# A change to a kernel

A Trainium2 kernel in Tile. Each change is traced through the code before it is run; then its result is given, and at the end why.

## The inputs

From the reference program:

~~~python
D_MODEL = 1024
BATCH = 1
SEQ = 256
DEPTH = 2
HEAD_DIM = 64
D_MIX = D_MODEL
POOL_WIDTH = D_MIX // 4
POOL_WINDOWS = (2, 4, 8, 16)
POOL_GROUP = POOL_WIDTH // len(POOL_WINDOWS)
MOBA_WIDTH = D_MIX // 4
MOBA_HEADS = MOBA_WIDTH // HEAD_DIM
MOBA_BLOCK = 256
MOBA_TOPK = 3
MOBA_QCHUNK = 32
DIL_WIDTH = D_MIX // 4
DIL_HEADS = DIL_WIDTH // HEAD_DIM
DILATIONS = ((128, 1), (512, 4), (2048, 16))
CONV_WIDTH = D_MIX - POOL_WIDTH - MOBA_WIDTH - DIL_WIDTH
CONV_KERNEL = 31
ROPE_THETA = 500000.0
ROPE_DIMS = HEAD_DIM // 4
D_FF = 2816
RMS_EPS = 1e-6
LN_EPS = 1e-5
NEG_INF = -1e30
OFF_POOL = 0
OFF_MOBA = OFF_POOL + POOL_WIDTH
OFF_DIL = OFF_MOBA + 3 * MOBA_WIDTH
OFF_CONV = OFF_DIL + 3 * DIL_WIDTH
D_IN = OFF_CONV + 2 * CONV_WIDTH
GRID_W = 64
CTX_LEN = 256
EPS = 1e-6
NEG_INF_2 = -1e30
MIX_WIDTH = D_MODEL
A_GROUPS = 4
A_CHUNK = 128
A_WIDTH = MIX_WIDTH // 2
A_GDIM = A_WIDTH // A_GROUPS
B_HEADS = 8
B_WIDTH = MIX_WIDTH - A_WIDTH
B_HDIM = B_WIDTH // B_HEADS
def setup_inputs(seed=0):
    out = dict(first_inputs(seed))
    for name, value in second_inputs(seed + 1).items():
        if name != "x":
            out[name + "_2"] = value
    return out
def setup_inputs(seed=0):
    import zlib
    import numpy as np
    out = dict(_drawn_inputs(seed))
    spreads = {}
    factors = {'conv_b': 6.396,
     'conv_ln_b': 8.0,
     'a_b_s_2': 3.235,
     'a_v_g_2': 5.624,
     'b_rpb_2': 6.343,
     'c_q_g_2': 8.0,
     'c_k_g_2': 8.0,
     'conv_b_2': 5.417}
    for name, (base, spread) in spreads.items():
        noise = np.random.default_rng([zlib.crc32(name.encode()), seed]).standard_normal(out[name].shape)
        drawn = base * np.exp(spread * noise) if base else spread * noise
        out[name] = __import__('jax').numpy.asarray(drawn.astype(out[name].dtype))
    for name, factor in factors.items():
        out[name] = (out[name] * factor).astype(out[name].dtype)
    return out
~~~

## The kernel

This version passes the check below. Parts that the changes do not touch are left out, as marked.

~~~python
import math
from contextlib import ExitStack
import numpy as np
import concourse.bass as bass
import concourse.tile as tile
from concourse import mybir
F32 = mybir.dt.float32
F32R = mybir.dt.float32r
I32 = mybir.dt.int32
AF = mybir.ActivationFunctionType
ALU = mybir.AluOpType
AX = mybir.AxisListType
PSUM = bass.MemoryType.PSUM
NOSYNC = mybir.DependencyInfo(mybir.DependencyClass.NoSync, mybir.DependencyReason.DATA)
D, DFF, S = 1024, 2816, 256
KD, KF = D // 128, DFF // 128
NEG = -1e30
NPOOL, PRB = 8, 3
NMM, NSP, NPY = 2, 3, 1
NHOLD = 2
HK, KM = 1, 1
KN = 20
EM = 6
RA, RB = 0.45, 2.4
SCALE = 0.125
RSQRT = (0.27405939, -4.24202642, 5.26542766, -0.903489949, 1.70681203)
TWO_PI = 2.0 * math.pi
def _const_tables():
    col = {}
    parts = []
    def put(name, arr):
        arr = np.asarray(arr, np.float32).reshape(128, -1)
        o = sum(p.shape[1] for p in parts)
        col[name] = (o, o + arr.shape[1])
        parts.append(arr)
# ... lines 36 to 39 left out
    dm = np.where(cnt > 0, np.log(np.maximum(cnt, 1).astype(np.float64)), NEG)
    for name, m in (("causal", cm), ("dil", dm)):
        put(name, np.concatenate([m[:128, :128], m[128:, :256]], axis=1))
    wnd = np.array([[2, 4], [8, 16]])
# ... lines 44 to 55 left out
def _rpb_index():
    q, k = np.arange(256)[:, None], np.arange(256)[None, :]
    r, qc, kr, kc = q // 64, q % 64, k // 64, k % 64
    c0 = np.clip(qc - 8, 0, 48)
    inside = (kc >= c0) & (kc < c0 + 16)
    idx = (kr - r + 7) * 31 + (kc - qc + 15)
    return np.where(inside, idx, 15 * 31)
def _cols(v):
    v = np.asarray(v)
    return np.ascontiguousarray(v.reshape(-1, 128).T)
def _fm(w, n0, n1):
    w = np.asarray(w)[:, n0:n1]
    return w.reshape(-1, 128, (n1 - n0) // 256, 256).transpose(2, 1, 0, 3)
def _tm(w, n0, n1, width=512):
    w = np.asarray(w)[:, n0:n1]
    return w.reshape(-1, 128, (n1 - n0) // width, width).transpose(2, 1, 0, 3)
_QKV = ((256, 768), (1024, 1536), (768, 1024), (1536, 1792))
def _layout(inputs):
# ... lines 74 to 94 left out
    def put(name, arr):
        o = sum(p.shape[1] for p in parts)
        col[name] = (o, o + arr.shape[1])
        parts.append(arr)
    for n in ("ffn1_norm", "mix_norm", "ffn2_norm", "pool_scale", "conv_w", "conv_b", "conv_ln_g",
              "conv_ln_b", "a_v_g_2", "conv_w_2", "conv_b_2", "norm_g_2", "c_2", "c_ctx_2", "b_ada_2"):
        put(n, _cols(x[n]))
# ... lines 102 to 109 left out
_PLAIN = ["final_norm", "w_ada_2", "b_ada_2", "norm_g_2", "a_b_s_2", "c_q_g_2", "c_k_g_2"]
def build(tc, a, out, col, ccol, stop=99):
    nc = tc.nc
    V, A, P, T = nc.vector, nc.scalar, nc.gpsimd, nc.tensor
    with ExitStack() as ctx:
        _build(ctx, tc, nc, V, A, P, T, a, out, col, ccol, stop)
def _build(ctx, tc, nc, V, A, P, T, a, out, col, ccol, stop):
    def pool(name, bufs, space=None, stack=None, side=None):
        kw = dict(space=space) if space is not None else {}
        if side is not None:
            kw["side"] = side
        return (stack or ctx).enter_context(tc.tile_pool(name=name, bufs=bufs, reuse_waits="tile", **kw))
# ... lines 122 to 129 left out
    xs = res.tile([128, 2, D], F32, name="xs")
    xc = res.tile([128, 2, D], F32, name="xc")
    cst = const.tile([128, a["consts"].shape[1]], F32, name="cst")
    par = const.tile([128, a["params"].shape[1]], F32, name="par")
# ... lines 134 to 139 left out
    junk = res.tile([128, 512], F32, name="junk")
    xT = [res.tile([128, KD, 512], F32R, name=n) for n in ("xTh", "xTl")]
    def C(name):
        lo, hi = ccol[name]
        return cst[:, lo:hi]
    def pcol(name, i):
        lo, _ = col[name]
        return par[:, lo + i:lo + i + 1]
# ... lines 148 to 151 left out
    def load_w(src, split=2):
        srcs = src if isinstance(src, list) else [src]
        k, n = sum(x.shape[1] for x in srcs), srcs[0].shape[2]
        raw = wraw.tile([128, 2048], F32, name="raw")[:, :k * n].rearrange("p (k n) -> p k n", n=n)
        k0 = 0
        for x in srcs:
            nc.sync.dma_start(raw[:, k0:k0 + x.shape[1]], x)
            k0 += x.shape[1]
        hi = whi.tile([128, 2048], F32R, name="hi")[:, :k * n].rearrange("p (k n) -> p k n", n=n)
        lo = wlo.tile([128, 2048], F32R, name="lo")[:, :k * n].rearrange("p (k n) -> p k n", n=n)
        step = -(-k // split)
        behind = hold.pop(0) if hold else ()
        for k0 in range(0, k, step):
            s = slice(k0, min(k, k0 + step))
            f = A.activation(hi[:, s], raw[:, s], AF.Copy)
            e = V.tensor_tensor(lo[:, s], raw[:, s], hi[:, s].bitcast(F32), op=ALU.subtract)
            for x, y in zip((f, e), behind):
                after(x, y)
        last_lo[:] = [e]
        return hi, lo
    def mm3(ps, l, r, li, ri, start, stop):
        lh, ll = l[0][li], l[1][li]
        rh, rl = r[0][ri], r[1][ri]
        f = T.matmul(ps, lh, rh, start=start, stop=False, skip_group_check=True)
        T.matmul(ps, lh, rl, start=False, stop=False, skip_group_check=True)
        e = T.matmul(ps, ll, rh, start=False, stop=stop, skip_group_check=True)
        return f, e
    def after(first, last):
        tc.add_manual_dep(first.ins, last.ins.name, NOSYNC, reason="groups of one bank in turn")
    def split(hi, lo, src, scale=None):
        return (A.activation(hi, src, AF.Copy),
                V.tensor_tensor(lo, src, hi.bitcast(F32), op=ALU.subtract))
    def rsqrt(v, n, root=1.0):
        y, t, u, w = (small.tile([128, n], F32, name=f"rs{i}", tag=f"rs{i}_{n}") for i in range(4))
# ... lines 186 to 192 left out
        V.scalar_tensor_tensor(u, t, RSQRT[1], t, op0=ALU.add, op1=ALU.mult)
        V.scalar_tensor_tensor(w, t, RSQRT[3], t, op0=ALU.add, op1=ALU.mult)
        V.scalar_tensor_tensor(u, u, RSQRT[2], y, op0=ALU.add, op1=ALU.mult)
        last_rsqrt[:] = [V.scalar_tensor_tensor(w, w, RSQRT[4], u, op0=ALU.add, op1=ALU.mult)]
        return w
    def rstd(ssum, n, count, eps):
        v = small.tile([128, n], F32, name="rv", tag=f"rv{n}")
        V.tensor_scalar(v, ssum, count * eps, None, op0=ALU.add)
        return rsqrt(v, n, math.sqrt(count))
    def sumsq(tts):
        ss = small.tile([128, 4, 2], F32, name="ss")
        for tt in tts:
            for h in range(2):
                A.activation(junk, xs[:, tt, h * 512:(h + 1) * 512], AF.Square,
                             accum_out=ss[:, tt, h:h + 1])
        return ss
    def rms_cols(ss, t0, nt):
        v = small.tile([128, nt], F32, name="ssv", tag=f"ssv{nt}")
        V.scalar_tensor_tensor(v, ss[:, t0:t0 + nt, 0], D * 1e-6, ss[:, t0:t0 + nt, 1],
                               op0=ALU.add, op1=ALU.add)
        return rsqrt(v, nt, math.sqrt(D))
    class Norm1:
        def __init__(self, gname, l):
            self.gain, self.l = gname, l
            self.ss, self.done = None, 0
        def half(self):
            h, self.done = self.done, self.done + 1
            if h == 0:
                self.ss = small.tile([128, 2, 2], F32, name="ssp")
# ... lines 222 to 224 left out
            for k in range(4 * h, 4 * h + 4, 2):
                ps = tp.tile([128, 2, 256], F32, name="xtp", tag="tp")
# ... lines 227 to 230 left out
                for kk in range(2):
                    g = pcol(self.gain, self.l * KD + k + kk)
                    hi, lo = xT[0][:, k + kk, :256], xT[1][:, k + kk, :256]
                    A.activation(hi, ps[:, kk], AF.Copy, scale=g)
                    V.scalar_tensor_tensor(lo, ps[:, kk], g, hi.bitcast(F32),
                                           op0=ALU.mult, op1=ALU.subtract)
        def finish(self):
            while self.done < 2:
                self.half()
            r = rms_cols(self.ss, 0, 2)
            pr = tp.tile([128, 256], F32, name="prb", tag="tp")
            for tt in range(2):
                T.matmul(pr[:, tt * 128:(tt + 1) * 128], r[:, tt:tt + 1].to_broadcast([128, 128]), ident,
                         start=True, stop=True)
            rb = pn.tile([128, 256], F32, name="rb", tag="dg")
            A.activation(rb, pr, AF.Copy)
            return r, rb
    def fm_pair(mm, w, mcols, n, name):
        ps = mm.tile([128, 2, n], F32, name=name, tag="mm")
        last = None
        for j in range(2):
            for k in range(KD):
                f, e = mm3(ps[:, j], w, xT, (slice(None), k, slice(j * 128, (j + 1) * 128)),
                           (slice(None), k, slice(0, n)), k == 0, k == KD - 1)
                if k == 0 and last is not None:
                    after(f, last)
            last = e
        return ps
    def ffn1(norm, nxt, wg, wu, wd, l, after_mixer, nside=0, early=None, between=None):
        with ExitStack() as st:
            work = pool("fwork", 2, stack=st, side="right")
            hp = pool("fh", 1, stack=st, side="right")
            banks = [pool(n, b, PSUM, st) for n, b in (("fa", 2), ("fb", 4))]
# ... lines 264 to 266 left out
            rh = small.tile([128, 2], F32, name="rh")
            V.tensor_scalar(rh, r, 0.5, None, op0=ALU.mult)
            hT = [hp.tile([128, KF, 256], F32R, name=n) for n in ("hTh", "hTl")]
            for m in range(0, KF, 2):
# ... lines 271 to 276 left out
                g = work.tile([128, 2, 256], F32, name="g")
                V.tensor_tensor(g, pg, rb[:, None, :].to_broadcast([128, 2, 256]), op=ALU.mult)
                A.activation(g, g, AF.Silu)
                h = work.tile([128, 2, 256], F32, name="h")
# ... lines 281 to 285 left out
            for half in range(2):
                bank = banks[half == (nxt is None)]
                py = [bank.tile([128, 512], F32, name="py", tag="mm") for _ in range(2)]
# ... lines 289 to 303 left out
    def rope_tables():
        with ExitStack() as st:
            w = pool("rwork", 1, stack=st)
            pi = w.tile([128, 2], I32, name="pi")
            nc.sync.dma_start(pi, a["pos"])
            pf = w.tile([128, 2], F32, name="pf")
            V.tensor_copy(pf, pi)
            ang = w.tile([128, 2, 8], F32, name="ang")
            for tt in range(2):
                V.tensor_scalar(ang[:, tt], C("inv"), pf[:, tt:tt + 1], None, op0=ALU.mult)
            kk = w.tile([128, 2, 8], F32, name="kk")
            big = 12582912.0
            V.tensor_scalar(kk, ang, 1.0 / TWO_PI, big, op0=ALU.mult, op1=ALU.add)
            V.tensor_scalar(kk, kk, big, None, op0=ALU.subtract)
            rem, left = TWO_PI, []
            for bits in (6, 14, 22):
# ... lines 320 to 330 left out
    def bc_mid(ap, n):
        return ap[:, None, :].to_broadcast([128, n, ap.shape[-1]])
    def mixer1(norm, nxt, l):
        w_fm, w_tm, w_out = a["w_in_fm"][l], a["w_in_tm"][l], a["w_out"][l]
        with ExitStack() as st:
            work = pool("mwork", 2, stack=st)
            keep = pool("mkeep", 1, stack=st)
            ta = pool("mta", 2, PSUM, st)
            mm = pool("mmm", 4, PSUM, st)
# ... lines 340 to 346 left out
            ga = pn.tile([128, 2, 256], F32, name="ga", tag="xv", bufs=3)
            V.tensor_tensor(ga, pa, rb2, op=ALU.mult)
            gg = pn.tile([128, 2, 256], F32, name="gg", tag="xv", bufs=3)
            V.tensor_tensor(gg, pg, rb2, op=ALU.mult)
            A.activation(gg, gg, AF.Tanh, scale=0.5)
            hc = keep.tile([128, 2, 30 + 256], F32, name="hc")
            P.memset(hc[:, :, 0:30], 0.0)
            V.scalar_tensor_tensor(hc[:, :, 30:], gg, 1.0, ga, op0=ALU.add, op1=ALU.mult)
            qkv = keep.tile([128, 2, 1536], F32, name="qkv")
            def qkv_part(n):
                cw = [load_w(w_tm[n][:, k0:k0 + 4]) for k0 in (0, 4)]
                pq = [mm.tile([128, 512], F32, name="pq", tag="mm") for _ in range(2)]
                for k in range(KD):
                    for tt in range(2):
                        mm3(pq[tt], xT, cw[k // 4], (slice(None), k, slice(tt * 128, tt * 128 + 128)),
                            (slice(None), k % 4), k == 0, k == KD - 1)
                for tt in range(2):
                    A.activation(qkv[:, tt, n * 512:(n + 1) * 512], pq[tt], AF.Copy,
                                 scale=r[:, tt:tt + 1])
            def scores(qo, mask, name):
                v8 = qkv[:, :, qo:qo + 512].rearrange("p t (h d) -> p t h d", d=64)
                t1, t2 = v8[:, :, :, 0:8], v8[:, :, :, 8:16]
                cb, sb = (t[:, :, None, :].to_broadcast([128, 2, 8, 8]) for t in (cs, sn))
                rt = [work.tile([128, 2, 8, 8], F32, name=f"rt{i}", bufs=1) for i in range(4)]
                P.tensor_tensor(rt[0], t1, cb, op=ALU.mult)
                P.tensor_tensor(rt[1], t2, sb, op=ALU.mult)
                P.tensor_tensor(rt[2], t2, cb, op=ALU.mult)
                P.tensor_tensor(rt[3], t1, sb, op=ALU.mult)
                P.tensor_tensor(t1, rt[0], rt[1], op=ALU.subtract)
                P.tensor_tensor(t2, rt[2], rt[3], op=ALU.add)
                qkT = keep.tile([128, 4, 256], F32, name="qkT")
                for tt in range(2):
                    ps = tp.tile([128, 4, 128], F32, name="pqk", tag="tp")
                    for b in range(4):
                        T.transpose(ps[:, b], qkv[:, tt, qo + b * 128:qo + (b + 1) * 128], ident)
                    A.activation(qkT[:, :, tt * 128:(tt + 1) * 128], ps, AF.Copy)
                e0 = work.tile([128, 4, 128], F32, name="e0", bufs=1)
                e1 = work.tile([128, 4, 256], F32, name="e1", bufs=1)
                mx = small.tile([128, 8], F32, name="mx")
                den = small.tile([128, 8], F32, name="den")
                for qt in range(2):
                    nk = 128 + 128 * qt
                    pss = [ta.tile([128, 2, nk], F32, name="ps", tag="ta") for _ in range(2)]
                    for i in range(2):
                        for par in range(2):
                            hs = slice(64 * par, 64 * par + 64)
                            T.matmul(pss[par][:, i], qkT[hs, i, qt * 128:qt * 128 + 128], qkT[hs, 2 + i, 0:nk],
                                     start=True, stop=True)
                    mk = mask[:, 0:128] if qt == 0 else mask[:, 128:384]
                    for par in range(2):
                        e = (e0, e1)[qt][:, 2 * par:2 * par + 2]
                        c0 = 4 * qt + 2 * par
                        mc = slice(c0, c0 + 2)
                        V.scalar_tensor_tensor(e, pss[par], SCALE, bc_mid(mk, 2), op0=ALU.mult, op1=ALU.add)
                        V.reduce_max(mx[:, mc], e, axis=AX.X, negate=True)
                        for i in range(2):
                            A.activation(e[:, i], e[:, i], AF.Exp, bias=mx[:, c0 + i:c0 + i + 1],
                                         accum_out=den[:, c0 + i:c0 + i + 1])
                        V.reciprocal(den[:, mc], den[:, mc])
                        V.tensor_tensor(e, e, den[:, mc, None].to_broadcast([128, 2, nk]), op=ALU.mult)
                pt0 = keep.tile([128, 4, 256], F32, name=f"pt0{name}")
                pt1 = keep.tile([128, 4, 128], F32, name=f"pt1{name}")
                for src, ko, dst in ((e0, 0, pt0[:, :, 0:128]), (e1, 0, pt0[:, :, 128:256]), (e1, 128, pt1)):
                    ps = tp.tile([128, 4, 128], F32, name="ppt", tag="tp")
                    for h in range(4):
                        T.transpose(ps[:, h], src[:, h, ko:ko + 128], ident)
                    A.activation(dst, ps, AF.Copy)
                return pt0, pt1
            def values(pt, vo, m0):
                pt0, pt1 = pt
                for j in range(2):
                    ps = ta.tile([128, 256], F32, name="pyv", tag="ta")
                    for tt in range(2):
                        for s in range(2):
                            h, c = 2 * j + s, 2 * s + j
                            T.matmul(ps[64 * s:64 * s + 64, 128 * tt:256], qkv[:, tt, vo + h * 64:vo + h * 64 + 64],
                                     (pt0, pt1)[tt][:, c], start=tt == 0, stop=tt == 1, skip_group_check=True)
                    split(mixT[0][:, m0 + j], mixT[1][:, m0 + j], ps)
            def pool_mix(pp):
                up = keep.tile([128, 2, 16 + 256], F32, name="up")
                P.memset(up[:, :, 0:16], 0.0)
                V.tensor_tensor(up[:, :, 16:], pp, rb2, op=ALU.mult)
                s2 = work.tile([128, 2, 272], F32, name="s2", bufs=1)
                P.tensor_tensor(s2[:, :, 1:], up[:, :, 1:], up[:, :, :-1], op=ALU.add)
                s4 = work.tile([128, 2, 272], F32, name="s4", bufs=1)
                P.tensor_tensor(s4[:, :, 3:], s2[:, :, 3:], s2[:, :, 1:-2], op=ALU.add)
                s8 = work.tile([128, 272], F32, name="s8", bufs=1)
                P.tensor_tensor(s8[:, 7:], s4[:, 1, 7:], s4[:, 1, 3:-4], op=ALU.add)
                s16 = work.tile([128, 272], F32, name="s16", bufs=1)
                P.tensor_tensor(s16[:, 15:], s8[:, 15:], s8[:, 7:-8], op=ALU.add)
                sums = ((s2[0:64, 0], s4[64:128, 0]), (s8[0:64], s16[64:128]))
                pl = keep.tile([128, 2, 256], F32, name="pl")
                rw, rc = C("pool_rw"), C("pool_rc").rearrange("p (j t) -> p j t", j=2)
                for j in range(2):
                    for s in range(2):
                        hs = slice(64 * s, 64 * s + 64)
                        sv = sums[j][s]
                        e = work.tile([128, 16], F32, name="pe16")
                        P.tensor_tensor(e[hs], sv[:, 16:32], rc[hs, j], op=ALU.mult)
                        P.tensor_tensor(pl[hs, j, 0:16], e[hs], up[hs, j, 16:32], op=ALU.subtract)
                        V.scalar_tensor_tensor(pl[hs, j, 16:], sv[:, 32:], rw[hs, j:j + 1], up[hs, j, 32:],
                                               op0=ALU.mult, op1=ALU.subtract)
                for j in range(2):
                    ps = tp.tile([128, 256], F32, name="pps", tag="tp")
                    for s in range(2):
                        hs = slice(64 * s, 64 * s + 64)
                        T.matmul(ps[hs], poolw[hs, l, j, :], pl[hs, j, :], start=True, stop=True)
                    sc = pcol("pool_scale", l * 2 + j)
                    A.activation(mixT[0][:, j], ps, AF.Copy, scale=sc)
                    V.scalar_tensor_tensor(mixT[1][:, j], ps, sc, mixT[0][:, j].bitcast(F32),
                                           op0=ALU.mult, op1=ALU.subtract)
            def conv_module():
                yc = keep.tile([128, 2, 256], F32, name="yc")
                yp = keep.tile([128, 256], F32, name="yp")
                for t in range(NPOOL):
                    pr = work.tile([128, 256], F32, name="pr", bufs=PRB)
                    A.activation(pr if t else yp, hc[:, 1, t:t + 256], AF.Copy,
                                 scale=pcol("conv_w", (l * 31 + t) * 2 + 1))
                    if t:
                        P.tensor_tensor(yp, yp, pr, op=ALU.add)
                for j, t0 in ((0, 0), (1, NPOOL)):
                    for t in range(t0, 31):
                        w = pcol("conv_w", (l * 31 + t) * 2 + j)
                        src = hc[:, j, t:t + 256]
                        if t == t0:
                            V.tensor_scalar(yc[:, j], src, w, None, op0=ALU.mult)
                        else:
                            V.scalar_tensor_tensor(yc[:, j], src, w, yc[:, j], op0=ALU.mult, op1=ALU.add)
                V.tensor_tensor(yc[:, 1], yc[:, 1], yp, op=ALU.add)
                for j in range(2):
                    A.activation(yc[:, j], yc[:, j], AF.Identity, scale=0.5, bias=pcol("conv_b", l * 2 + j))
                pm = ta.tile([128, 256], F32, name="pm", tag="ta")
                for j in range(2):
                    T.matmul(pm, mean.to_broadcast([128, 128]), yc[:, j], start=j == 0, stop=j == 1)
                for j in range(2):
                    V.tensor_tensor(yc[:, j], yc[:, j], pm, op=ALU.subtract)
                sq = work.tile([128, 2, 272], F32, name="sq", tag="s2", bufs=1)[:, :, :256]
                A.activation(sq, yc, AF.Square)
                pv = tp.tile([128, 2], F32, name="pv", tag="tp")
                for tt in range(2):
                    for j in range(2):
                        T.matmul(pv[:, tt:tt + 1], sq[:, j, tt * 128:tt * 128 + 128], mean,
                                 start=j == 0 and tt == 0, stop=j == 1, skip_group_check=True)
                rl = rstd(pv, 2, 1.0, 1e-5)
                prl = tp.tile([128, 256], F32, name="prl", tag="tp")
                for tt in range(2):
                    T.matmul(prl[:, tt * 128:(tt + 1) * 128], rl[:, tt:tt + 1].to_broadcast([128, 128]),
                             ident, start=True, stop=True)
                for j in range(2):
                    V.tensor_tensor(yc[:, j], yc[:, j], prl, op=ALU.mult)
                    A.activation(yc[:, j], yc[:, j], AF.Identity, scale=pcol("conv_ln_g", l * 2 + j),
                                 bias=pcol("conv_ln_b", l * 2 + j))
                th = work.tile([128, 2, 272], F32, name="th", tag="s4", bufs=1)[:, :, :256]
                A.activation(th, yc, AF.Tanh, scale=0.5)
                V.scalar_tensor_tensor(yc, th, 1.0, yc, op0=ALU.add, op1=ALU.mult)
                A.activation(mixT[0][:, 6:8], yc, AF.Copy, scale=0.5)
                V.scalar_tensor_tensor(mixT[1][:, 6:8], yc, 0.5, mixT[0][:, 6:8].bitcast(F32),
                                       op0=ALU.mult, op1=ALU.subtract)
            qkv_part(0)
            pp = fm_pair(mm, load_w(w_fm[2]), 0, 256, "pp")
            pt_moba = scores(0, C("causal"), "m")
            qkv_part(1)
            pool_mix(pp)
            qkv_part(2)
            pt_dil = scores(512, C("dil"), "d")
            conv_module()
            values(pt_moba, 1024, 2)
            values(pt_dil, 1280, 4)
            po = [[mm.tile([128, 512], F32, name="po", tag="mm") for _ in range(2)] for _ in range(2)]
            for k0 in range(0, KD, 2):
                cw = load_w(w_out[k0 // 2])
                def part(k, half):
                    for tt in range(2):
                        mm3(po[tt][half], mixT, cw, (slice(None), k, slice(tt * 128, tt * 128 + 128)),
                            (slice(None), k - k0, slice(half * 512, half * 512 + 512)), k == 0, k == KD - 1)
                ks = (k0, k0 + 1)
                for k, half in ([(k, h) for k in ks for h in range(2)] if k0 < KD - 2 else
                                [(k, h) for h in range(2) for k in ks]):
                    part(k, half)
                    if k == KD - 1:
# ... lines 527 to 529 left out
                        if half == 0:
                            nxt.half()
    def row_bc(src, n=128):
        return src.rearrange("(o d) -> o d", o=1).to_broadcast([n, src.shape[0]])
    scr = ctx.enter_context(tc.tile_pool(name="scr", bufs=1, space=bass.MemoryType.DRAM))
    sc_c = const.tile([128, 2, KD], F32, name="sc_c")
    ones = const.tile([128, 1], F32, name="ones")
    P.memset(ones, 1.0)
    mean = const.tile([128, 1], F32, name="mean")
    P.memset(mean, 1.0 / 256)
    poolw = const.tile([128, 2, 2, 64], F32, name="poolw")
    cs = const.tile([128, 2, 8], F32, name="cs")
    sn = const.tile([128, 2, 8], F32, name="sn")
    def setup():
        nc.sync.dma_start(par[:, 16:], a["params"][:, 16:])
        for s, n in enumerate(("c_2", "c_ctx_2")):
            lo, hi = col[n]
            A.activation(sc_c[:, s], par[:, lo:hi], AF.Silu)
        yield
        nc.sync.dma_start(cst[:, 128:], a["consts"][:, 128:])
        nc.sync.dma_start(poolw, a["pool_w"])
        nc.sync.dma_start(xc, a["ctx_2"].rearrange("(t p) d -> p t d", p=128))
        rope_tables()
        yield
    mods = [(const.tile([128, 6, KD, 2], F32, name=f"modc{l}"),
             scr.tile([2, 2, 2, 512], F32, name=f"rows{l}")) for l in range(2)]
    aacc = [res.tile([128, 1024], F32, name=f"aacc{s}") for s in range(2)]
    def ada(l, v):
        modc, rows = mods[l]
        ns = 2 if l == 0 or v < 2 else 1
        for k in range(KD):
            if k % 2 == 0:
                raw = wraw.tile([128, 2048], F32, name="raw").rearrange("p (k n) -> p k n", k=2)
# ... lines 563 to 575 left out
        ps = tp.tile([128, 512], F32, name="par_", tag="tp")[:nr]
# ... lines 577 to 581 left out
        br = pn.tile([128, 512], F32, name="abr", tag="xv", bufs=3)[:nr]
# ... lines 583 to 585 left out
        V.tensor_tensor(br, ps, br, op=ALU.add)
        if v % 3 < 2:
            pt = tp.tile([128, 4, 128], F32, name="padt", tag="tp")[:, :, :nr]
# ... lines 589 to 593 left out
        else:
            i = v // 3
            gp = pn.tile([128, 512], F32, name="agp", tag="xv", bufs=3)[:nr]
# ... lines 597 to 603 left out
    def ada_steps(l):
        for v in range(6):
            yield from ada(l, v)
    side = [ada_steps(l) for l in range(2)]
    owed, left = [0.0], [0]
    def side_steps(n):
        owed[0], left[0] = 0.0, n
    def tick(n, l=0):
        owed[0] += n
        while owed[0] >= 1 and left[0] > 0:
            owed[0] -= 1
            left[0] -= 1
            next(side[l], None)
    def block1():
        norms = [Norm1(g, l) for l in range(2) for g in ("ffn1_norm", "mix_norm", "ffn2_norm")] + [None]
        for l in range(2):
            n = norms[3 * l:]
            ffn1(n[0], n[1], a["ffn1_gate"][l], a["ffn1_up"][l], a["ffn1_down"][l], l, False, RA, (setup(), None)[l])
            mixer1(n[1], n[2], l)
            ffn1(n[2], n[3], a["ffn2_gate"][l], a["ffn2_up"][l], a["ffn2_down"][l], l, True, (RA, 0.0)[l],
                 between=(None, even_ctx)[l])
    def final_norm1():
        ss = sumsq((0, 1))
        r = rms_cols(ss, 0, 2)
        for h in range(2):
            hs = slice(512 * h, 512 * h + 512)
            gB = pn.tile([128, 512], F32, name="gB", tag="xv", bufs=3)
            nc.sync.dma_start(gB, row_bc(a["final_norm"][hs]))
            for tt in range(2):
                V.scalar_tensor_tensor(xs[:, tt, hs], xs[:, tt, hs], r[:, tt:tt + 1], gB,
                                       op0=ALU.mult, op1=ALU.mult)
    def X(tt):
        return xs[:, tt] if tt < 2 else xc[:, tt - 2]
    def modulation(l, i, ns):
        modc = mods[l][0]
        t = pn.tile([128, KD, 2], F32, name="acol")
        lo = col["norm_g_2"][0] + (l * 4 + 2 * i) * KD
        V.scalar_tensor_tensor(t[:, :, 0:ns], modc[:, 1 + 3 * i, :, 0:ns], 1.0,
                               par[:, lo:lo + KD, None].to_broadcast([128, KD, ns]),
                               op0=ALU.add, op1=ALU.mult)
        return t, modc[:, 3 * i]
    def squares(tt, dst):
        for h in range(2):
            A.activation(junk, X(tt)[:, h * 512:(h + 1) * 512], AF.Square, accum_out=dst[:, h:h + 1])
    def stats2(s):
        ss = small.tile([128, 2, 2], F32, name="ssp")
        for t in range(2):
            squares(2 * s + t, ss[:, t])
        r = rms_cols(ss, 0, 2)
        dg = pn.tile([128, 2, 128], F32, name="dg")
        for t in range(2):
            V.tensor_scalar(dg[:, t], ident, r[:, t:t + 1], None, op0=ALU.mult)
        return dg
    def prenorm2(s, mod, src=None, dg=None):
# ... lines 658 to 660 left out
        for k in range(0, KD, 2):
            ps = tp.tile([128, 2, 256], F32, name="xtp", tag="tp")
            v = pn.tile([128, 2, 256], F32, name="xv", bufs=3)
            for kk in range(2):
                ks = slice((k + kk) * 128, (k + kk + 1) * 128)
                for t in range(2):
                    o = ps[:, kk, t * 128:(t + 1) * 128]
                    if dg is None:
                        T.transpose(o, src[:, t, ks], ident)
                    else:
                        T.matmul(o, X(2 * s + t)[:, ks], dg[:, t], start=True, stop=True)
                A.activation(v[:, kk], ps[:, kk], AF.Identity, scale=acol[:, k + kk, s:s + 1],
                             bias=shift[:, k + kk, s:s + 1])
            parts.append(split(xT[0][:, k:k + 2, cs_], xT[1][:, k:k + 2, cs_], v))
        return parts
    def gate_rows(rows, i, ns):
        for s in range(ns):
            nc.sync.dma_start(aacc[s], row_bc(rows[i, s].rearrange("h n -> (h n)")))
        return aacc
    def post_evict(src, tt, c0, gB, ysb, ss, i):
        n = src.shape[-1]
        A.activation(junk[:, :n], src, AF.Square, accum_out=ss[:, tt, i:i + 1])
        def gated():
            V.tensor_tensor(ysb[:, tt, c0:c0 + n], src, gB[:, c0:c0 + n], op=ALU.mult)
        if i < 2:
            gated()
        else:
            return gated
    def post_apply(tt, ysb, ss, gated, dst=None):
        if gated:
            v = small.tile([128, 1], F32, name="ssv", tag="ssv1")
# ... lines 692 to 702 left out
    def tm_tiles(mms, lhs, w, tts, name, cut=False):
        cw = [load_w(w[:, k0:k0 + 4]) for k0 in (0, 4)]
        for i, tt in enumerate(tts):
            n = 256 if cut and tt == tts[-1] else 512
            for c0 in range(0, 512, n):
                ps = mms[min(i, len(mms) - 1)].tile([128, 512], F32, name=name, tag="mm")[:, :n]
                for k in range(KD):
                    mm3(ps, lhs, cw[k // 4], (slice(None), k, slice(tt * 128, tt * 128 + 128)),
                        (slice(None), k % 4, slice(c0, c0 + n)), k == 0, k == KD - 1)
                yield (tt, ps, c0) if cut else (tt, ps)
    def fm_wide(mm, w, j, name, streams=(0, 1)):
        ps = mm.tile([128, 512], F32, name=name, tag="mm")
        for s in streams if len(streams) == 1 else (None,):
            cs_ = slice(0, 512) if s is None else slice(256 * s, 256 * s + 256)
            for k in range(KD):
                mm3(ps[:, cs_], w, xT, (slice(None), k, slice(j * 128, (j + 1) * 128)),
                    (slice(None), k, cs_), k == 0, k == KD - 1)
        return ps
    def mm3_pair(ps, l, r, lf, rf):
        halves = [slice(64 * s, 64 * s + 64) for s in range(2)]
        for li, ri in ((0, 0), (0, 1), (1, 0)):
            for s, hs in enumerate(halves):
                T.matmul(ps[s], l[li][(hs,) + lf], r[ri][(hs,) + rf], start=(li, ri) == (0, 0),
                         stop=li == 1, skip_group_check=True)
    def transpose_to(dst, e, nb):
        ps = tp.tile([128, nb, 128], F32, name="ppt", tag="tp")
        for b in range(nb):
            T.transpose(ps[:, b], e[:, b * 128:(b + 1) * 128], ident)
        A.activation(dst, ps, AF.Copy)
    def pv_pair(py, v, pt, cols, nkt, last):
        ends = []
        for kt in range(nkt):
            for s in range(2):
                f = T.matmul(py[64 * s:64 * s + 64], v[:, kt, cols[s]], pt[s][:, kt], start=kt == 0,
                             stop=kt == nkt - 1, skip_group_check=True)
                if kt == 0:
                    for e in last:
                        after(f, e)
                if kt == nkt - 1:
                    ends.append(f)
        return ends
    def tile_after(tt, ysb, ss, gated, mod, sq, dst=None):
# ... lines 745 to 750 left out
        for h in range(2):
# ... lines 752 to 754 left out
            else:
                f = A.activation(ysb[:, tt, hs], X(tt)[:, hs], AF.Copy, scale=r)
        if t:
            def norm():
                parts = prenorm2(s, mod, ysb[:, 2 * s:2 * s + 2])
                if ysb.shape[1] == 2:
                    hold[:] = [()] + [parts[HK]] * NHOLD
            return norm
    def out_norm(l, ns, w_out, lhs, mms, keep, mod):
        rows = mods[l][1]
        ysb = keep.tile([128, 2 * ns, D], F32, name="ysb")
        ss = small.tile([128, 4, 3], F32, name="ss3")
        sq = [small.tile([128, 2, 2], F32, name="ssp") for _ in range(2)]
# ... lines 768 to 782 left out
    def even_ctx():
        carry.append(modulation(0, 0, 2))
        prenorm2(1, carry[0], dg=stats2(1))
    def mixer_even(l, mod, mod_next):
# ... lines 787 to 789 left out
        with ExitStack() as st:
            st0 = ExitStack()
            gm = pool("egm", 1, stack=st0, side="right")
            keep = pool("ekeep", 1, stack=st)
            qT = [keep.tile([128, 4, 512], F32R, name=n) for n in ("qTh", "qTl")]
            kT = [keep.tile([128, 4, 512], F32R, name=n) for n in ("kTh", "kTl")]
            vb = keep.tile([128, 4, 512], F32, name="vb")
            vn = gm.tile([128, 4, 512], F32, name="vn")
            u = [t[:, h * 512:h * 512 + 512] for t in aacc for h in range(2)]
            st6 = small.tile([128, 4, 6], F32, name="st6")
            mv = small.tile([128, 4, 2], F32, name="mv")
            def gmlp():
                wst = pn.tile([128, 4, 128], F32, name="wst", tag="xv", bufs=3)
                nc.sync.dma_start(wst, a["a_w_s_t"])
                bsB = pn.tile([128, 4, 128], F32, name="bsB", tag="xv", bufs=3)
                nc.sync.dma_start(bsB.rearrange("p g i -> p (g i)"),
                                  row_bc(a["a_b_s_2"][l // 2].rearrange("g i -> (g i)")))
                for g in range(4):
                    ps = tp.tile([128, 4, 128], F32, name="psg", tag="tp")
                    for tt in tts:
                        T.matmul(ps[:, tt], vn[:, tt, g * 128:(g + 1) * 128], wst[:, g], start=True, stop=True)
                    ya = pn.tile([128, 4, 128], F32, name="ya", tag="xv", bufs=3)
                    V.scalar_tensor_tensor(ya, ps, pcol("a_v_g_2", g), bc_mid(bsB[:, g], 4),
                                           op0=ALU.mult, op1=ALU.add)
                    ya = ya.rearrange("p t i -> p (t i)")
                    V.tensor_tensor(u[g], ya, u[g], op=ALU.mult)
            with ExitStack() as st2:
# ... lines 817 to 821 left out
                def va(tt):
                    ps = mm.tile([128, 512], F32, name="pva", tag="mm")
                    for k in range(KD):
                        mm3(ps, xT, cva[k // 4], (slice(None), k, slice(tt * 128, tt * 128 + 128)),
                            (slice(None), k % 4), k == 0, k == KD - 1)
                    A.activation(vn[:, tt], ps, AF.Gelu_apprx_tanh)
                    V.bn_stats(st6[:, tt], vn[:, tt])
                    V.bn_aggr(mv[:, tt], st6[:, tt])
                def u_part(c, w, streams):
                    cs_ = slice(256 * streams[0], 256 * streams[-1] + 256)
                    for j in range(2):
                        ps = fm_wide(mm, w, j, "pfm", streams)
                        A.activation(u[2 * c + j][:, cs_], ps[:, cs_], AF.Gelu_apprx_tanh)
# ... lines 835 to 843 left out
                for tt in tts:
                    V.tensor_scalar(vn[:, tt], vn[:, tt], mv[:, tt, 0:1], rv[:, tt:tt + 1],
                                    op0=ALU.subtract, op1=ALU.mult)
                gmlp()
                for c in range(2):
# ... lines 849 to 855 left out
            with ExitStack() as st2:
                work = pool("ework2", 4, stack=st2, side="right")
                sp = pool("esp", NSP, PSUM, st2)
                pyp = pool("epy", NPY, PSUM, st2)
                def biases(i):
                    rp = []
                    for s in range(2):
                        rp.append(pn.tile([128, 2, 256], F32, name="rp", tag="xv", bufs=3))
                        nc.sync.dma_start(rp[s], a["rpb"][2 * i + s])
                    return rp
                def weights(i, qt, rp):
                    ps = [sp.tile([128, 512], F32, name="psx", tag="s") for _ in range(2)]
                    mm3_pair(ps, qT, kT, (i, slice(qt * 128, qt * 128 + 128)), (i,))
                    mx = small.tile([128, 2], F32, name="mx2", bufs=4)
                    den = small.tile([128, 2], F32, name="den2", bufs=4)
                    es = [work.tile([128, 512], F32, name="ex") for _ in range(2)]
                    pt = [work.tile([128, 4, 128], F32, name="ptx") for _ in range(2)]
                    for s, e in enumerate(es):
                        V.scalar_tensor_tensor(e[:, :256], ps[s][:, :256], SCALE, rp[s][:, qt], op0=ALU.mult,
                                               op1=ALU.add)
                        A.activation(e[:, 256:], ps[s][:, 256:], AF.Copy, scale=SCALE)
                        V.reduce_max(mx[:, s:s + 1], e, axis=AX.X, negate=True)
                        A.activation(e, e, AF.Exp, bias=mx[:, s:s + 1], accum_out=den[:, s:s + 1])
# ... lines 879 to 882 left out
                for i in range(4):
                    rp = biases(i)
                    if i == 0:
                        ahead = []
                        for tt, ps in tm_tiles([mm], xT, w_tm[1], tts, "pvb"):
                            A.activation(vb[:, tt], ps, AF.Copy)
                            if tt in (0, 1):
                                ahead.append(weights(i, len(ahead), rp))
                        for g in range(4):
                            split(mixT[0][:, g], mixT[1][:, g], u[g])
                    py = pyp.tile([128, 2, 256], F32, name="pyb")
# ... lines 894 to 898 left out
                    ps = [sp.tile([128, 2, 256], F32, name="psc", tag="s") for _ in range(2)]
# ... lines 900 to 903 left out
                    for s in range(2):
                        mx = small.tile([128, 2], F32, name="mx2", bufs=4)
                        den = small.tile([128, 2], F32, name="den2", bufs=4)
                        V.reduce_max(mx, ps[s], axis=AX.X, negate=True)
                        V.tensor_scalar(mx, mx, SCALE, None, op0=ALU.mult)
                        e = work.tile([128, 512], F32, name="ex")
                        for qt in range(2):
                            A.activation(e[:, qt * 256:qt * 256 + 256], ps[s][:, qt], AF.Exp, bias=mx[:, qt:qt + 1],
                                         scale=SCALE, accum_out=den[:, qt:qt + 1])
                        V.reciprocal(den, den)
                        for qt in range(2):
                            V.tensor_scalar(e[:, qt * 256:qt * 256 + 256], e[:, qt * 256:qt * 256 + 256],
                                            den[:, qt:qt + 1], None, op0=ALU.mult)
                        pt.append(work.tile([128, 4, 128], F32, name="ptx"))
# ... lines 918 to 925 left out
    def conv_taps(ps, m, l, dst, nseg):
        w = [pcol("conv_w_2", (l * 3 + t) * 2 * KF + m) for t in range(3)]
        A.activation(dst, ps, AF.Identity, scale=w[1], bias=pcol("conv_b_2", l * 2 * KF + m))
        p3 = ps.rearrange("p (s t) -> p s t", s=nseg)
        d3 = dst.rearrange("p (s t) -> p s t", s=nseg)
        V.scalar_tensor_tensor(d3[:, :, 1:], p3[:, :, :-1], w[0], d3[:, :, 1:], op0=ALU.mult, op1=ALU.add)
        V.scalar_tensor_tensor(d3[:, :, :-1], p3[:, :, 1:], w[2], d3[:, :, :-1], op0=ALU.mult, op1=ALU.add)
    def conv_ffn(l, ns, mod_next, dst=None):
# ... lines 934 to 936 left out
        with ExitStack() as st:
# ... lines 938 to 940 left out
            ysb = xc if ns == 1 else keep.tile([128, 2 * ns, D], F32, name="ysb")
            ss = small.tile([128, 4, 3], F32, name="ss3")
            sq = [small.tile([128, 2, 2], F32, name="ssp") for _ in range(2)] if dst is None else None
            gmax = max(g1 - g0 for g0, g1 in groups)
            hT = [keep.tile([128, gmax, n], F32R, name=nm) for nm in ("chh", "chl")]
            tts = tuple(range(2 * ns))
            side_steps(24)
            def act(pa, pg, ms, hi, lo, nseg):
                shape = [128, len(pa), 256 * nseg]
                ta = work.tile([128, 512], F32, name="ta")[:, :shape[1] * shape[2]]
                tg = work.tile([128, 512], F32, name="tg")[:, :shape[1] * shape[2]]
                ta, tg = (t.rearrange("p (j t) -> p j t", j=shape[1]) for t in (ta, tg))
                for j, m in enumerate(ms):
                    conv_taps(pa[j], m, l, ta[:, j], nseg)
                    conv_taps(pg[j], KF + m, l, tg[:, j], nseg)
                A.activation(tg, tg, AF.Silu)
                V.tensor_tensor(ta, ta, tg, op=ALU.mult)
                split(hi, lo, ta)
            def down(half, g0, g1, tail):
                cols = [[(0, 256), (256, 512)] if tail and t == tts[-1] else [(0, 512)] for t in tts]
                ps = [[mm.tile([128, 512], F32, name="pyd", tag="mm")[:, :c1 - c0] for c0, c1 in cols[t]] for t in tts]
                def one(t, k, cw, kb, i=None):
                    for j, (c0, c1) in enumerate(cols[t]):
                        if i in (None, j):
                            mm3(ps[t][j], hT, cw, (slice(None), k, slice(t * 128, t * 128 + 128)),
                                (slice(None), k - kb, slice(c0, c1)), k == 0, k == g1 - g0 - 1)
# ... lines 967 to 982 left out
            def down_last(g0, g1):
                cw = [load_w([w_down[h][:, k:k + 2] for h in range(2)]) for k in range(g0, g1, 2)]
                for t in tts:
                    ps = [mm.tile([128, 512], F32, name="pyd", tag="mm") for _ in range(2)]
                    for k in range(g1 - g0):
                        if t == tts[-1] and k == KM:
                            later.pop()()
                        for h in range(2):
                            mm3(ps[h], hT, cw[k // 2], (slice(None), k, slice(t * 128, t * 128 + 128)),
                                (slice(None), 2 * h + k % 2), k == 0, k == g1 - g0 - 1)
                    yield t, ps
# ... lines 994 to 1020 left out
                def evict(tt, ps, half, c0):
                    n, i, c0 = ps.shape[-1], half + (c0 > 0), half * 512 + c0
                    yv = ysb[:, tt, c0:c0 + n]
                    if len(groups) == 1:
                        return post_evict(ps, tt, c0, gt[tt // 2], ysb, ss, i)
                    if g0 == 0:
                        A.activation(yv, ps, AF.Copy)
                        return
                    V.tensor_tensor(yv, ps, yv, op=ALU.add)
                    if last:
                        return post_evict(yv, tt, c0, gt[tt // 2], ysb, ss, i)
                def finish(tt, gated):
                    f = tile_after(tt, ysb, ss, gated, mod, sq, dst)
                    if f:
                        later.append(f)
# ... lines 1036 to 1049 left out
    def mixer_odd(l, mod_next):
        w_qkv, w_out = a["w_qkv"], a["w_out_c"]
        mixT = [t[:, :, 256:] for t in xT]
        with ExitStack() as st:
            keep = pool("okeep", 1, stack=st)
            qT = keep.tile([128, 16, 256], F32R, name="qTo")
            kT = [keep.tile([128, 4, 512], F32R, name=n) for n in ("kToh", "kTol")]
# ... lines 1057 to 1062 left out
            gq = work.tile([128, 2, 64], F32, name="gq")
# ... lines 1064 to 1066 left out
            tab = work.tile([128, 2, 2, 4, 32], F32, name="tab")
# ... lines 1068 to 1071 left out
            ssk = small.tile([128, 4, 4], F32, name="ssk")
            ssx = [small.tile([128, 2, 8], F32, name=f"ssx{c}") for c in range(2)]
            rq = []
            def head_sumsq(src, dst, nh):
                sq = work.tile([128, 512], F32, name="sq", tag="eo", bufs=4).rearrange("p (h d) -> p h d", d=64)[:, :nh]
                A.activation(sq.rearrange("p h d -> p (h d)"), src, AF.Square)
                V.reduce_sum(dst, sq, axis=AX.X)
            def rope(src, tb, nh):
                t = [work.tile([128, 8, 32], F32, name=f"rp{i}")[:, :nh] for i in range(4)]
                for i, o in enumerate((0, 32, 0, 32)):
                    V.tensor_tensor(t[i], src[:, :, o:o + 32], bc_mid(tb[:, i], nh), op=ALU.mult)
                return t
            pending = []
            def behind(f, *args):
                pending.append((f, args))
            def flush():
                for f, args in pending:
                    f(*args)
                pending.clear()
            def transpose_q(qs, dst):
                ps = tp.tile([128, 4, 128], F32, name="pqt", tag="tp")
                for b in range(4):
                    T.transpose(ps[:, b], qs[:, b].bitcast(F32), ident)
                A.activation(dst, ps, AF.Copy)
            def transpose_k(kd, tt):
                ps = tp.tile([128, 4, 128], F32, name="pkt", tag="tp")
                for g in range(4):
                    T.transpose(ps[:, g], kd[:, g].rearrange("p s d -> p (s d)"), ident)
                split(*(t[:, :, tt * 128:(tt + 1) * 128] for t in kT), ps)
            def q_part(c):
                for tt, pq in tm_tiles([mm], xT, w_qkv[c], (0, 1), "pq"):
# ... lines 1103 to 1105 left out
                    qr = pn.tile([128, 512], F32, name="qr", tag="xv", bufs=3)
# ... lines 1107 to 1109 left out
                    for h0 in (0, 4):
                        qs = pn.tile([128, 4, 128], F32R, name="qs", tag="xv", bufs=3)
# ... lines 1112 to 1114 left out
                rs = small.tile([128, 16], F32, name=f"rq{c}")
# ... lines 1116 to 1118 left out
            for tt, pk in tm_tiles([mm], xT, w_qkv[2], (0, 1, 2, 3), "pkv"):
# ... lines 1120 to 1125 left out
                kd = pn.tile([128, 4, 2, 64], F32, name="kd", tag="xv", bufs=3)
# ... lines 1127 to 1140 left out
            def attend(i):
                py = pyp.tile([128, 256], F32, name="pyo")
# ... lines 1143 to 1145 left out
                for qt in range(2):
                    qs = slice(qt * 128, qt * 128 + 128)
                    ps = [sp.tile([128, 512], F32, name="pso") for _ in range(2)]
# ... lines 1149 to 1153 left out
                    mx = small.tile([128, 2], F32, name="mx2", bufs=4)
                    den = small.tile([128, 2], F32, name="den2", bufs=4)
                    sc = rq[i // 4][:, qt, 2 * (i % 4):2 * (i % 4) + 2]
                    es = [work.tile([128, 512], F32, name="eo", bufs=4) for _ in range(2)]
                    pt = [work.tile([128, 4, 128], F32, name="pto", bufs=4) for _ in range(2)]
# ... lines 1159 to 1187 left out
def kernel(**inputs):
    import concourse.bacc as bacc
    from concourse.bass_utils import run_bass_kernel_spmd
    arrays, col, ccol = _layout(inputs)
    nc = bacc.Bacc("TRN2", target_bir_lowering=False, num_devices=1)
    aps = {n: nc.dram_tensor(f"in_{n}", v.shape, mybir.dt.from_np(v.dtype), kind="ExternalInput").ap()
           for n, v in arrays.items()}
    out = nc.dram_tensor("out_0", (S, D), F32, kind="ExternalOutput").ap()
    with tile.TileContext(nc) as tc:
        build(tc, aps, out, col, ccol)
    r = run_bass_kernel_spmd(nc, [{f"in_{n}": v for n, v in arrays.items()}], core_ids=[0])
    return r.results[0]["out_0"].reshape(1, S, D)
~~~

## The check

Each version is built for the chip and then run in the instruction-level simulator with its race detector on. The run must end, and the outputs must be finite and agree with the reference within bounds. A version can fail by a data race, a semaphore race, a deadlock, NaN or inf, wrong values, a read of memory that it has not written, or a refusal by the build. The simulator fills memory that was never written with NaN and refuses most reads of bytes that still belong to an earlier tile. Tile gives a tile its slot at its first write; tiles of one tag take their slots in the order in which the code first writes them, while other ready work may be reordered; a deadlock over slots is found when the kernel is built. The race detector takes semaphore waits and drains, with what follows from them, as order. Queue order serves between TensorE's matmuls and transposes, except in the row-tile case below; on another engine it does not order a compute instruction's write after an earlier compute instruction's read, whatever the distance. It also counts as data races, when nothing orders them, two engines on one PSUM bank and 32-partition quadrant, reads included; two matmuls from different row tiles of one tiling mode into one bank and quadrant; and two Pool instructions in which different Q7 cores both read or both write the same 16 partitions, the cores being counted from each operand's start partition. A wait on an engine's compute instruction covers its earlier compute instructions. Most reads of SBUF or PSUM bytes last written under another tensor's name are refused, padding included.

## Change 1, to the kernel above

~~~diff
--- before.py
+++ after.py
@@ -15,7 +15,6 @@
 D, DFF, S = 1024, 2816, 256
 KD, KF = D // 128, DFF // 128
 NEG = -1e30
-NPOOL, PRB = 8, 3
 NMM, NSP, NPY = 2, 3, 1
 NHOLD = 2
 HK, KM = 1, 1
@@ -368,12 +367,12 @@
                 t1, t2 = v8[:, :, :, 0:8], v8[:, :, :, 8:16]
                 cb, sb = (t[:, :, None, :].to_broadcast([128, 2, 8, 8]) for t in (cs, sn))
                 rt = [work.tile([128, 2, 8, 8], F32, name=f"rt{i}", bufs=1) for i in range(4)]
-                P.tensor_tensor(rt[0], t1, cb, op=ALU.mult)
-                P.tensor_tensor(rt[1], t2, sb, op=ALU.mult)
-                P.tensor_tensor(rt[2], t2, cb, op=ALU.mult)
-                P.tensor_tensor(rt[3], t1, sb, op=ALU.mult)
-                P.tensor_tensor(t1, rt[0], rt[1], op=ALU.subtract)
-                P.tensor_tensor(t2, rt[2], rt[3], op=ALU.add)
+                V.tensor_tensor(rt[0], t1, cb, op=ALU.mult)
+                V.tensor_tensor(rt[1], t2, sb, op=ALU.mult)
+                V.tensor_tensor(rt[2], t2, cb, op=ALU.mult)
+                V.tensor_tensor(rt[3], t1, sb, op=ALU.mult)
+                V.tensor_tensor(t1, rt[0], rt[1], op=ALU.subtract)
+                V.tensor_tensor(t2, rt[2], rt[3], op=ALU.add)
                 qkT = keep.tile([128, 4, 256], F32, name="qkT")
                 for tt in range(2):
                     ps = tp.tile([128, 4, 128], F32, name="pqk", tag="tp")
@@ -457,22 +456,14 @@
                                            op0=ALU.mult, op1=ALU.subtract)
             def conv_module():
                 yc = keep.tile([128, 2, 256], F32, name="yc")
-                yp = keep.tile([128, 256], F32, name="yp")
-                for t in range(NPOOL):
-                    pr = work.tile([128, 256], F32, name="pr", bufs=PRB)
-                    A.activation(pr if t else yp, hc[:, 1, t:t + 256], AF.Copy,
-                                 scale=pcol("conv_w", (l * 31 + t) * 2 + 1))
-                    if t:
-                        P.tensor_tensor(yp, yp, pr, op=ALU.add)
-                for j, t0 in ((0, 0), (1, NPOOL)):
-                    for t in range(t0, 31):
+                for j, E in ((1, P), (0, V)):
+                    for t in range(31):
                         w = pcol("conv_w", (l * 31 + t) * 2 + j)
                         src = hc[:, j, t:t + 256]
-                        if t == t0:
-                            V.tensor_scalar(yc[:, j], src, w, None, op0=ALU.mult)
+                        if t == 0:
+                            E.tensor_scalar(yc[:, j], src, w, None, op0=ALU.mult)
                         else:
-                            V.scalar_tensor_tensor(yc[:, j], src, w, yc[:, j], op0=ALU.mult, op1=ALU.add)
-                V.tensor_tensor(yc[:, 1], yc[:, 1], yp, op=ALU.add)
+                            E.scalar_tensor_tensor(yc[:, j], src, w, yc[:, j], op0=ALU.mult, op1=ALU.add)
                 for j in range(2):
                     A.activation(yc[:, j], yc[:, j], AF.Identity, scale=0.5, bias=pcol("conv_b", l * 2 + j))
                 pm = ta.tile([128, 256], F32, name="pm", tag="ta")
@@ -503,9 +494,9 @@
                 V.scalar_tensor_tensor(mixT[1][:, 6:8], yc, 0.5, mixT[0][:, 6:8].bitcast(F32),
                                        op0=ALU.mult, op1=ALU.subtract)
             qkv_part(0)
+            qkv_part(1)
+            pt_moba = scores(0, C("causal"), "m")
             pp = fm_pair(mm, load_w(w_fm[2]), 0, 256, "pp")
-            pt_moba = scores(0, C("causal"), "m")
-            qkv_part(1)
             pool_mix(pp)
             qkv_part(2)
             pt_dil = scores(512, C("dil"), "d")
~~~

### Trace

1. The hunks, in order.
 - `NPOOL, PRB = 8, 3` is deleted.
 - In `scores`, six `tensor_tensor` instructions move from P to V. They touch `rt0`..`rt3` (`[128,2,8,8]`, `bufs=1`), `cs`, `sn` and the rope columns of `qkv`.
 - In `conv_module`, `yp` (`keep`) and `pr` (`work`, `bufs=PRB`) go, with eight activations, seven Pool adds and the closing V add. The 31 taps of `yc[:, 1]` go to P and the 31 of `yc[:, 0]` stay on V, through `E.tensor_scalar` and `E.scalar_tensor_tensor`.
 - In the call list, `qkv_part(1)` and `scores(0, ...)` come before `pp = fm_pair(...)`. This touches PSUM tags `mm`, `ta` and `tp` and the weight pools.

2. Deleted constants. Is `NPOOL` or `PRB` still named? The printed uses were `range(NPOOL)`, `bufs=PRB` and `((0, 0), (1, NPOOL))`, and the diff removes all three. The neighbouring line `NMM, NSP, NPY = 2, 3, 1` stays. No printed line is left with an undefined name.

3. Rope on V. For `qo=0`, `v8` covers columns 0..511, eight heads of 64; `t1` is columns 0..7 of each head and `t2` columns 8..15. The writer of those bytes is `A.activation(qkv[:, tt, n * 512:(n + 1) * 512], pq[tt], ...)` with n=0; for `qo=512` it is n=1.
 - Could V overwrite `t1` before `rt[3]` has read it? `V.tensor_tensor(t1, rt[0], rt[1], ...)` is issued after `V.tensor_tensor(rt[3], t1, sb, ...)`. Queue order alone would not settle a write after a read on V, but all are accesses to Tile tiles, and Tile records the read and write and emits the wait.
 - Each `rt` is written by V before it is read under the same name. Both inputs start at partition 0, so the start quadrants agree and the Vector hang condition is not met. All operands are F32 in SBUF and `tensor_tensor` is a Vector operation.

4. Second use of `rt`. `scores(512, ...)` makes `rt0`..`rt3` again with one slot. The release of the first tile depends on its last readers, the subtract and the add, which depend on nothing in the second call. No slot cycle arises.

5. Removed conv block. `yp` and `pr` had no readers except the removed adds. Does the new loop write all of `yc[:, 1]`? With j=1, t=0 the slice is `hc[:, 1, 0:256]` and `tensor_scalar` writes all 256 columns. t=1 reads `hc[:, 1, 1:257]`, t=15 reads `15:271`, t=30 reads `30:286`, the end of the 286 columns. The weight index is `(l*31+t)*2+1`, from `l*62+1` to `l*62+61`; the old code used the same index. The first 30 columns of `hc` come from `P.memset(hc[:, :, 0:30], 0.0)` and the rest from the V instruction after it. The sum has the same 31 terms in another order, a rounding difference only.

6. Ordering on the conv chain. Each P tap reads and writes `yc[:, 1]` on all 128 partitions, starting at partition 0, so core k serves partitions 16k to 16k+15 in every one of them. The Trainium skill (GPSIMD Engine Reference) warns of a Pool instruction that reads partitions a different core wrote just before; here the same core wrote them, and Tile tracks the pair besides. V's chain writes 256 other columns of `yc`. The next reader, `A.activation(yc[:, j], yc[:, j], AF.Identity, ...)`, depends on P for j=1 and V for j=0 through Tile. No unordered access is found.

7. Legality of the P taps. The operands are F32 in SBUF: `hc`, `par` through `pcol`, and `yc`; none is in PSUM, so the rule that GpSimd cannot touch PSUM is kept. The instruction is another matter. Is `E.scalar_tensor_tensor` with `E = P` an instruction that Pool accepts, with a `[128,1]` pointer scalar and two tensor inputs?
 - All printed Pool work in the base kernel is `P.memset` and `P.tensor_tensor`.
 - In `pool_mix` the P sequence makes `e[hs]` and `pl[hs, j, 0:16]`, while the fused `V.scalar_tensor_tensor(pl[hs, j, 16:], ...)` goes to V.
 - The removed block scaled each tap on A with `scale=pcol(...)`, into its own `pr` tile, and left P only `P.tensor_tensor(yp, yp, pr, op=ALU.add)`. A fused tap on P would have needed neither A nor the `pr` slots.
 - The Trainium skill's GPSIMD page names memset, tensor_copy, iota and `tensor_tensor` among the ordinary Pool operations, and its VectorE page describes `scalar_tensor_tensor` among Vector instructions. It states no ban for Pool.
 The printed lines do not prove a refusal, but this stays open: 30 such instructions per layer, with `tensor_scalar` by pointer before them, are the only new instruction kinds on an engine.

8. Reordered calls, PSUM. Tag `mm` has four slots in `mmm`. The old order of allocations was pq,pq,pp,pq,pq; the new one is pq,pq,pq,pq,pp. The four `pq` tiles are freed by the A copies into `qkv`. `pp` takes the next slot and is freed by `V.tensor_tensor(up[:, :, 16:], pp, rb2, ...)`, before the `pq` tiles of `qkv_part(2)` need more than the remaining slots. `pa` and `pg` are read before `qkv_part(0)`. No wait points forward.

9. Reordered calls, data. `scores(0)` reads columns 0..511 only, complete after `qkv_part(0)`; `qkv_part(1)` writes 512..1023. `pp` reads `xT`, unchanged through the mixer. `qkT` in `keep` has one slot, used by the two `scores` calls in the same order as before. `ta` and `tp` tiles are each evicted inside their function. `load_w` is called in the order cw,cw,cw,cw,w, each set read by the matmuls right behind it, never more than two held at once; the old order also held two.

10. Space. SBUF loses `yp` (1 KiB) and three `pr` slots (3 KiB) per partition and gains nothing, so no space refusal follows.

11. Weighing. Order, slots, values and written bytes close in steps 3 to 6, 8 and 9. What remains is step 7. If Pool does not take the fused two-tensor instruction with a pointer scalar, the build stops before any simulation, on every schedule. If it does, the riskiest access is the in-place P chain on `yc[:, 1]`, closed by the shared partition start and Tile's tracking. The shape of the base code, which goes around a fused Pool tap at the cost of A work and extra tiles, tilts the forecast a little towards a refusal by the build, with a pass close behind.

Verdict before the run: the build refuses it (chance of passing: 42 in 100).

### Result

The version was refused by the build.

~~~text
ValueError: I-2658: Engine Pool is invalid for TensorScalarPtr instruction. Must be DVE. A scalar_tensor_tensor runs only on the Vector engine (DVE), and the compiler refuses the program. Use nc.vector.scalar_tensor_tensor
  line 1170, in _build: block1()
  line 613, in block1: mixer1(n[1], n[2], l)
  line 503, in mixer1: conv_module()
  line 466, in conv_module: E.scalar_tensor_tensor(yc[:, j], src, w, yc[:, j], op0=ALU.mult, op1=ALU.add)
~~~

## Trying a fix

Step 7 already found this. Instruction `I-2658` is the `E.scalar_tensor_tensor` of line 466 with `E = P`, the first fused tap; `mixer1` reaches it through line 503. Line 464's `tensor_scalar` on Pool came before it without complaint, so only the fused form needs splitting.

~~~diff
--- before.py
+++ after.py
@@ -463,4 +463,8 @@
                         if t == 0:
                             E.tensor_scalar(yc[:, j], src, w, None, op0=ALU.mult)
+                        elif j == 1:
+                            pr = work.tile([128, 256], F32, name="pr", bufs=2)
+                            E.tensor_scalar(pr, src, w, None, op0=ALU.mult)
+                            E.tensor_tensor(yc[:, j], yc[:, j], pr, op=ALU.add)
                         else:
                             E.scalar_tensor_tensor(yc[:, j], src, w, yc[:, j], op0=ALU.mult, op1=ALU.add)
~~~

Pool now gets 31 `tensor_scalar` and 30 `tensor_tensor` instructions per layer, and the fused form stays on V. Two `pr` slots cost 2 KiB per partition against the 4 KiB that `yp` and three `pr` slots gave back. Tile orders each slot's reuse, as with `pe16`. A later build check may still refuse the pointer `tensor_scalar` on Pool, and the reordered calls have not yet been simulated; both seem less likely than a pass. Chance of passing: 84 in 100.

The patched version passed the check.

The pass confirms that the build takes `tensor_scalar` and `tensor_tensor` on Pool for these taps; no run tested the rope and call-order hunks alone, and nothing was run on a chip. The remark that step 7 "already found this" says too much: step 7 left the refusal open. The patch cures the fault: no `scalar_tensor_tensor` is issued on Pool any more. It gives up the single fused instruction per tap, at 30 more Pool instructions per layer and two `pr` slots. The scaling could also sit on A, as in the removed lines.

## Why change 1 failed

The rule that decides comes from the message: a `scalar_tensor_tensor` runs only on the Vector engine, and the message names no exception. In the first kernel the fused taps were issued as `V.scalar_tensor_tensor`, and of the work on the taps Pool got only the additions into `yp`, so the build had nothing to refuse there.

On a chip. The build refuses this version, so no program exists and nothing reaches a chip.

The trace in hindsight. The forecast of a refusal was right. Step 7 decided it, picking out the fused tap as the open question, but it inferred the ban from how the earlier code was arranged and did not know it, so that was a guess; the message settles it.

Step 7 rightly counts `tensor_scalar` by pointer among the new instruction kinds on Pool; the patched version passes with 31 of them per layer. It is false in that the removed block scaled each tap "into its own `pr` tile": the tap at t=0 went into `yp`. Its count of 30 fused taps per layer holds, t=1 to 30. Step 6 is false in that each P tap "reads and writes" `yc[:, 1]`: the tap at t=0 only writes it, which leaves the finding as it is.

Step 10's "three `pr` slots (3 KiB)" holds: `PRB = 3` tiles of `[128, 256]` F32 are 1 KiB per partition each.

Step 9 is false in that `xT` is "unchanged through the mixer": near its end `mixer1` calls `nxt.half()`, which writes `xT[0][:, k + kk, :256]` and the same part of `xT[1]`. In the code that comes after the matmuls of `pp`, so `pp` still reads the values it needs. Step 9's count of two held weight sets follows from the printed calls, but the sizes of the weight pools are left out. The failing version was never simulated; the patched version keeps the rope and call-order hunks, and its pass bears out steps 3, 4, 8 and 9 in their finding of no fault there.

To carry over. When a change moves an existing instruction to another engine, here through the loop variable `E`, check for each instruction kind that the new engine accepts it: `scalar_tensor_tensor` is refused on Pool, while the `tensor_scalar` with `ALU.mult` and the `tensor_tensor` with `ALU.add` of these taps are accepted there.
